# A change to a kernel

A Trainium2 kernel in raw Bass. Each change is traced through the code before it is run; then its result is given, and at the end why.

## The inputs

From the reference program:

~~~python
D_MODEL = 1024
BATCH = 1
SEQ = 256
DEPTH = 2
MOBA_HEADS = 8
MOBA_HEAD_DIM = 64
MOBA_WIDTH = MOBA_HEADS * MOBA_HEAD_DIM
MOBA_BLOCK = 256
MOBA_TOPK = 3
ROPE_THETA = 10000.0
RET_HEADS = 4
RET_QK_DIM = 128
RET_V_DIM = 256
RET_QK_WIDTH = RET_HEADS * RET_QK_DIM
RET_V_WIDTH = RET_HEADS * RET_V_DIM
RET_CHUNK = 256
PEER_N_KEYS = 128
PEER_N_EXPERTS = PEER_N_KEYS * PEER_N_KEYS
PEER_HEADS = 8
PEER_KEY_DIM = 256
PEER_TOPK = 16
PEER_TOKEN_CHUNK = 128
DN_ALPHA = (2.0 * DEPTH) ** 0.25
DN_BETA = (8.0 * DEPTH) ** -0.25
LN_EPS = 1e-5
NEG = -1e30
IN_SIZES = (MOBA_WIDTH, MOBA_WIDTH, MOBA_WIDTH, RET_QK_WIDTH, RET_QK_WIDTH, RET_V_WIDTH, RET_V_WIDTH, D_MODEL, D_MODEL)
IN_WIDTH = sum(IN_SIZES)
SPLIT_POINTS = tuple(int(v) for v in np.cumsum(IN_SIZES)[:-1])
kernel_name = 'hybrid_moba_retnet_peer_deepnorm'
_drawn_inputs = setup_inputs
def setup_inputs(seed: int = 0) -> dict:
    key = jax.random.key(seed)
    ks = jax.random.split(key, 14)
    f32 = jnp.float32
    offsets = np.concatenate([[0], np.cumsum(IN_SIZES)])
    col_scale = np.ones((IN_WIDTH,), np.float32)
    col_scale[offsets[2]:offsets[3]] = DN_BETA
    col_scale[offsets[5]:offsets[6]] = DN_BETA
    x = jax.random.normal(ks[0], (BATCH, SEQ, D_MODEL), f32)
    w_in = jax.random.normal(ks[1], (DEPTH, D_MODEL, IN_WIDTH), f32) * (D_MODEL ** -0.5) * jnp.asarray(col_scale)
    w_moba_out = jax.random.normal(ks[2], (DEPTH, MOBA_WIDTH, D_MODEL), f32) * (MOBA_WIDTH ** -0.5) * DN_BETA
    w_ret_out = jax.random.normal(ks[3], (DEPTH, RET_V_WIDTH, D_MODEL), f32) * (RET_V_WIDTH ** -0.5) * DN_BETA
    w_out = jax.random.normal(ks[4], (DEPTH, D_MODEL, D_MODEL), f32) * (D_MODEL ** -0.5) * DN_BETA
    ln1_g = 1.0 + 0.02 * jax.random.normal(ks[5], (DEPTH, D_MODEL), f32)
    ln1_b = 0.02 * jax.random.normal(ks[6], (DEPTH, D_MODEL), f32)
    peer_w_query = jax.random.normal(ks[7], (DEPTH, D_MODEL, PEER_HEADS * PEER_KEY_DIM), f32) * (D_MODEL ** -0.5)
    peer_sub_keys = jax.random.normal(ks[8], (DEPTH, 2, PEER_N_KEYS, PEER_KEY_DIM // 2), f32) * ((PEER_KEY_DIM // 2) ** -0.5)
    peer_u = jax.random.normal(ks[9], (DEPTH, PEER_N_EXPERTS, D_MODEL), f32) * (D_MODEL ** -0.5)
    peer_v = jax.random.normal(ks[10], (DEPTH, PEER_N_EXPERTS, D_MODEL), f32) * DN_BETA
    ln2_g = 1.0 + 0.02 * jax.random.normal(ks[11], (DEPTH, D_MODEL), f32)
    ln2_b = 0.02 * jax.random.normal(ks[12], (DEPTH, D_MODEL), f32)
    return {'x': x, 'w_in': w_in, 'w_moba_out': w_moba_out, 'w_ret_out': w_ret_out, 'w_out': w_out,
            'ln1_g': ln1_g, 'ln1_b': ln1_b, 'peer_w_query': peer_w_query, 'peer_sub_keys': peer_sub_keys,
            'peer_u': peer_u, 'peer_v': peer_v, 'ln2_g': ln2_g, 'ln2_b': ln2_b}
def setup_inputs(seed=0):
    import zlib
    import numpy as np
    out = dict(_drawn_inputs(seed))
    spreads = {}
    factors = {}
    for name, (base, spread) in spreads.items():
        noise = np.random.default_rng([zlib.crc32(name.encode()), seed]).standard_normal(out[name].shape)
        drawn = base * np.exp(spread * noise) if base else spread * noise
        out[name] = __import__('jax').numpy.asarray(drawn.astype(out[name].dtype))
    for name, factor in factors.items():
        out[name] = (out[name] * factor).astype(out[name].dtype)
    return out
~~~

## The kernel

This version passes the check below. Parts that the changes do not touch are left out, as marked.

~~~python
from contextlib import ExitStack
import concourse.bass as bass
from concourse import mybir
F32 = mybir.dt.float32
I32 = mybir.dt.int32
U32 = mybir.dt.uint32
ALU = mybir.AluOpType
ACT = mybir.ActivationFunctionType
AX_X = mybir.AxisListType.X
P = 128
D = 1024
KD = D // P
SEQ = 256
NT = SEQ // P
DEPTH = 2
IN_WIDTH = 6656
BLK = 512
MH, MD = 8, 64
RH, RK, RV = 4, 128, 256
PH, PK, NKEY, NSEL = 8, 128, 128, 16
NEXP = NKEY * NKEY
ALPHA = (2.0 * DEPTH) ** 0.25
EPS = 1e-5
SCALE = MD ** -0.5
GELU_C = 0.7978845608028654
GELU_A = 0.044715
LOWEST = -3.0e38
HEADS = NT * PH
UNITS = ([("in", n) for n in range(IN_WIDTH // BLK)]
         + [("moba", 0), ("ret", 0), ("moba", 1), ("ret", 1), ("out", 0), ("out", 1), ("keys", 0)]
         + [("query", n) for n in range(4)])
W_RING = 3
UNIT = KD * BLK
assert len(UNITS) % W_RING == 0
U_RING = 8
DIAGS = 4
IDX_BUFS = 3
assert (HEADS - 1) % IDX_BUFS == 0
D_FILLS = ([(b, t) for b in ("q_a", "k_a", "q_r") for t in range(NT)]
           + [("s0", g) for g in range(2)] + [("s1", g) for g in range(4)]
           + [("k_r", t) for t in range(NT)]
           + [("sc0", g) for g in range(2)] + [("sc1", g) for g in range(2)]
           + [(b, t) for b in ("g_r0", "g_r1") for t in range(NT)]
           + [("ya", t) for t in range(NT)]
           + [("yr", t, g) for t in range(NT) for g in range(2)]
           + [("br", hf, w, g) for hf in range(2) for g in range(2) for w in range(2)]
           + [("mix", hf, t) for hf in range(2) for t in range(NT)])
A_FILLS = ([("xT", t, g) for t in range(NT) for g in range(2)]
           + [("v_a", t) for t in range(NT)]
           + [(b, t) for b in ("qaT", "kaT") for t in range(NT)]
# ... lines 51 to 57 left out
ND, NA = len(D_FILLS), len(A_FILLS)
assert ND % 4 == 0 and NA % 4 == 0
CONSTS = {}
# ... lines 61 to 65 left out
N_CONST = _at
def build(nc, x, w_in, w_moba_out, w_ret_out, w_out, ln1_g, ln1_b, peer_w_query, peer_sub_keys,
          peer_u, peer_v, ln2_g, ln2_b, consts, out):
    ctx = ExitStack()
    with ctx:
        def sb(name, cols, dt=F32):
            return ctx.enter_context(nc.sbuf_tensor(name, [P, cols], dt))
        def sem(name):
            return ctx.enter_context(nc.semaphore(name))
        const_sb = sb("const_sb", N_CONST)
# ... lines 76 to 84 left out
        t512 = sb("t512", BLK)
        small = sb("small", 512)
        def const(name):
            o, w = CONSTS[name]
            return const_sb[:, o:o + w]
        ident, alpha_i, mask = const("ident"), const("alpha_i"), const("mask")
# ... lines 91 to 96 left out
        def cut(whole, sizes):
            at, parts = 0, []
            for s in sizes:
                parts.append(whole[:, at:at + s])
                at += s
            assert at <= whole.shape[-1]
            return parts
        va, vr, gr, gT, p0, p1, pT0, pT1 = cut(
            arena, (NT * 512, NT * D, NT * D, 2 * KD * SEQ, MH * P, MH * SEQ, MH * SEQ, MH * P))
# ... lines 106 to 108 left out
        gT = gT.rearrange("p (k s) -> p k s", s=SEQ)
# ... lines 110 to 114 left out
        xs = x_sb[:, :].rearrange("p (t n) -> p t n", t=NT)
        xT = xT_sb[:, :].rearrange("p (k s) -> p k s", k=KD)
        mergedT = merged_sb[:, :].rearrange("p (k s) -> p k s", k=KD)
# ... lines 118 to 120 left out
        yaT = ya_sb[:, :].rearrange("p (c s) -> p c s", s=SEQ)
        yrT = yr_sb[:, :].rearrange("p (c s) -> p c s", s=SEQ)
# ... lines 123 to 126 left out
        qT_ring, key_T, diags, cur, cur2 = cut(merged_sb, (2 * SEQ, 2 * NKEY, DIAGS * P, 2 * NKEY, 2 * NKEY))
        qT_ring = qT_ring.rearrange("p (r s) -> p r s", r=2)
        key_T = key_T.rearrange("p (q k) -> p q k", q=2)
# ... lines 130 to 138 left out
        stats = stats.rearrange("p (n c) -> p n c", c=6)
        mv = mv.rearrange("p (n c) -> p n c", c=2)
# ... lines 141 to 148 left out
        banks = ctx.enter_context(nc.psum_tensor("banks", [P, 8, BLK], F32))
        acc = banks[:, 4:6, :]
        x_ps = banks[:, 6:8, :].rearrange("p a n -> p (a n)")
        def d_bank(*name):
            return banks[:, D_FILLS.index(name) % 4, :]
        def a_bank(*name):
            return banks[:, 4 + A_FILLS.index(name) % 4, :]
        const_in = sem("const_in")
        lnp_in = sem("lnp_in")
        w_in_sem = [sem(f"w_arrived{s}") for s in range(W_RING)]
        w_used = sem("w_used")
        d_full, d_used = sem("d_full"), sem("d_used")
        a_full, a_used = sem("a_full"), sem("a_used")
# ... lines 162 to 166 left out
        q_full, q_used = sem("q_full"), sem("q_used")
        s_full, s_used = sem("s_full"), sem("s_used")
# ... lines 169 to 184 left out
        v_flat = peer_v.rearrange("l e d -> (l e) d")
        def unit(kind, n):
            k = UNITS.index((kind, n))
            tile = w_ring[:, (k % W_RING) * UNIT:(k % W_RING + 1) * UNIT]
            if kind == "moba":
                return tile[:, 0:4 * BLK].rearrange("p (k n) -> p k n", k=4)
            if kind == "keys":
                return tile[:, 0:2 * PK].rearrange("p (q d) -> p q d", q=2)
            return tile.rearrange("p (k n) -> p k n", k=KD)
        def rot_slot(src, t):
            return {"q_a": 0, "k_a": 2, "q_r": 0, "k_r": 2}[src] + t
        def head_of(t, g, c):
            return g + 2 * c if t == 0 else 4 * (g // 2) + g % 2 + 2 * c
        block = ctx.enter_context(nc.Block())
        @block.sync
        def _(sp):
            sp.dma_start(xs, x[0].rearrange("(t p) n -> p t n", p=P)).then_inc(const_in, 16)
            sp.dma_start(const_sb[:, :], consts).then_inc(const_in, 16)
            with sp.Fori(0, DEPTH) as l:
                for k, (kind, n) in enumerate(UNITS):
                    cols = slice(n * BLK, (n + 1) * BLK)
                    if kind == "keys":
                        src = peer_sub_keys[l].rearrange("q k d -> k q d")
                    else:
                        w = {"in": w_in, "moba": w_moba_out, "ret": w_ret_out, "out": w_out,
                             "query": peer_w_query}[kind]
                        src = w[l, :, cols].rearrange("(k p) n -> p k n", p=P)
                    sp.wait_ge(w_used, l * len(UNITS) + k + 1)
                    sp.dma_start(unit(kind, n), src).then_inc(w_in_sem[k % W_RING], 16)
            for t in range(NT):
                sp.wait_ge(ln2_done, NT * (DEPTH - 1) + t + 2)
                sp.dma_start(out[0, t * P:(t + 1) * P, :], xs[:, t, :]).then_inc(out_done, 16)
            sp.wait_ge(out_done, 16 * NT)
        @block.gpsimd
        def _(pool):
            def u_gather(i, b, j):
                pool.wait_ge(u_used, i * NSEL + j + 1)
                pool.sem_inc(order, 1)
                pool.indirect_dma_start(u_rows[:, j % U_RING, :], None, u_flat,
                                        bass.IndirectOffsetOnAxis(ap=idx[b][:, j:j + 1], axis=0)
                                        ).then_inc(u_in[j % U_RING], 16)
            def v_gather(i, b, j):
                pool.wait_ge(v_used, i * NSEL + j + 1)
                pool.sem_inc(order, 1)
                pool.indirect_dma_start(v_rows[:, j % U_RING, :], None, v_flat,
                                        bass.IndirectOffsetOnAxis(ap=idx[b][:, j:j + 1], axis=0)
                                        ).then_inc(v_in[j % U_RING], 16)
            def take(i, b):
                pool.wait_ge(sel_done, i + 1)
                pool.sem_inc(order, 1)
                pool.tensor_copy(idx[b], idx_next).then_inc(idx_moved, 1)
                pool.wait_ge(idx_moved, i + 1)
                pool.sem_inc(idx_taken, 1)
            with pool.Fori(0, DEPTH) as l:
                take(l * HEADS, 0)
                for j in range(NSEL):
                    u_gather(l * HEADS, 0, j)
                with pool.Fori(1, HEADS, IDX_BUFS) as h:
                    for step in range(IDX_BUFS):
                        b = (1 + step) % IDX_BUFS
                        i = l * HEADS + h + step
                        take(i, b)
                        for j in range(NSEL):
                            u_gather(i, b, j)
                            v_gather(i - 1, (b - 1) % IDX_BUFS, j)
                for j in range(NSEL):
                    v_gather(l * HEADS + HEADS - 1, (HEADS - 1) % IDX_BUFS, j)
        @block.tensor
        def _(pe):
# ... lines 254 to 256 left out
            with pe.Fori(0, DEPTH) as l:
                def unit_in(kind, n):
                    k = UNITS.index((kind, n))
                    pe.wait_ge(w_in_sem[k % W_RING], l * (16 * len(UNITS) // W_RING) + 16 * (k // W_RING + 1))
                    return unit(kind, n)
                def d_start(*name):
                    pe.wait_ge(d_used, l * ND + D_FILLS.index(name) + 1)
                    return d_bank(*name)
                def a_start(*name):
                    pe.wait_ge(a_used, l * NA + A_FILLS.index(name) + 1)
                    return a_bank(*name)
                def d_ready(*name):
                    pe.wait_ge(d_used, l * ND + D_FILLS.index(name) + 5)
                def a_ready(*name):
                    pe.wait_ge(a_used, l * NA + A_FILLS.index(name) + 5)
                def transposes(tiles, bank):
                    for c, tile in enumerate(tiles):
                        last = pe.transpose(bank[:, c * P:(c + 1) * P], tile, ident)
                    return last
# ... lines 276 to 283 left out
                def block_(kind, n, name):
                    w = unit_in("in", n)
                    start, full = (d_start, d_full) if kind == "d" else (a_start, a_full)
                    for t in range(NT):
                        bank = start(name, t)
                        for k in range(KD):
                            last = pe.matmul(bank, xT[:, k, t * P:(t + 1) * P], w[:, k, :],
                                             start=(k == 0), stop=(k == KD - 1))
                        last.then_inc(full, 1)
                    pe.wait_ge(full, fills(full, name))
                    pe.sem_inc(w_used, 1)
                def fills(full, name):
                    if full is d_full:
                        return l * ND + D_FILLS.index((name, NT - 1)) + 1
                    return l * NA + A_FILLS.index((name, NT - 1)) + 1
                def qk_transposes(src, dst):
                    for t in range(NT):
                        d_ready(src, t)
                        bank = a_start(dst, t)
                        r = rot_slot(src, t)
                        transposes([rot[:, r, c * P:(c + 1) * P] for c in range(4)], bank).then_inc(a_full, 1)
# ... lines 305 to 381 left out
                for b in range(4):
                    w = unit_in("in", 9 + b)
                    for g in range(2):
# ... lines 385 to 390 left out
                        last.then_inc(a_full, 1)
                    pe.wait_ge(a_full, l * NA + A_FILLS.index(("gate", b, 1)) + 1)
                    pe.sem_inc(w_used, 1)
                d_ready("yr", 1, 1)
# ... lines 395 to 398 left out
                                   bank).then_inc(a_full, 1)
                a_ready("yrT", 1, 1)
                for hf in range(2):
                    wm, wr = unit_in("moba", hf), unit_in("ret", hf)
                    for g in range(2):
                        for which, (w, y, kk) in enumerate(((wm, yaT, 4), (wr, yrT, KD))):
                            bank = d_start("br", hf, g, which)
                            for c in range(2):
                                col = (2 * g + c) * P
                                for k in range(kk):
                                    last = pe.matmul(bank[:, c * SEQ:(c + 1) * SEQ], w[:, k, col:col + P],
                                                     y[:, k, :], start=(k == 0), stop=(k == kk - 1))
                            last.then_inc(d_full, 1)
                    pe.wait_ge(d_full, l * ND + D_FILLS.index(("br", hf, 1, 1)) + 1)
                    pe.sem_inc(w_used, 2)
                d_ready("br", 1, 1, 1)
                for hf in range(2):
                    w = unit_in("out", hf)
                    for t in range(NT):
                        bank = d_start("mix", hf, t)
                        for k in range(KD):
                            last = pe.matmul(bank, mergedT[:, k, t * P:(t + 1) * P], w[:, k, :],
                                             start=(k == 0), stop=(k == KD - 1))
                        last.then_inc(d_full, 1)
                    pe.wait_ge(d_full, l * ND + D_FILLS.index(("mix", hf, 1)) + 1)
                    pe.sem_inc(w_used, 1)
                for t in range(NT):
                    pe.wait_ge(ln1_done, l * NT + t + 1)
                    for g in range(2):
                        bank = a_start("x1T", t, g)
                        transposes([xs[:, t, (4 * g + c) * P:(4 * g + c + 1) * P] for c in range(4)],
                                   bank).then_inc(a_full, 1)
                nq = 2 + 2 * PH
                keys = unit_in("keys", 0)
                for q in range(2):
                    pe.wait_ge(q_used, l * nq + q + 1)
                    pe.transpose(banks[:, q, 0:NKEY], keys[:, q, :], ident).then_inc(q_full, 1)
                pe.wait_ge(q_full, l * nq + 2)
                pe.sem_inc(w_used, 1)
                a_ready("x1T", 1, 1)
                def queries(hp):
                    w = unit_in("query", hp // 4)
                    pe.wait_ge(q_used, l * nq + 2 + hp + 1)
                    for k in range(KD):
                        last = pe.matmul(banks[:, hp % 2, 0:SEQ], w[:, k, (hp % 4) * P:(hp % 4 + 1) * P],
                                         xT[:, k, :], start=(k == 0), stop=(k == KD - 1))
                    last.then_inc(q_full, 1)
                    if hp % 4 == 3:
                        pe.wait_ge(q_full, l * nq + 2 + hp + 1)
                        pe.sem_inc(w_used, 1)
                def head_scores(hp):
                    pe.wait_ge(q_used, l * nq + 2 + hp + 3)
                    pe.wait_ge(s_used, l * (2 * PH + 2) + hp + 1)
                    for c in range(NT):
                        last = pe.matmul(banks[:, 2 + hp % 2, c * NKEY:(c + 1) * NKEY],
                                         qT_ring[:, hp % 2, c * P:(c + 1) * P], key_T[:, hp % 2, :],
                                         start=True, stop=True)
                    last.then_inc(s_full, 1)
                for hp in range(2 * PH):
                    queries(hp)
                    if hp >= 1:
                        head_scores(hp - 1)
                head_scores(2 * PH - 1)
                for c in range(NT):
                    pe.wait_ge(acc_free, l * NT + c + 1)
                    for hf in range(2):
                        pe.matmul(acc[:, hf, :], alpha_i, xs[:, c, hf * BLK:(hf + 1) * BLK], start=True, stop=False)
                    def sum_head(i, closes=False):
                        for j in range(NSEL):
                            pe.wait_ge(diag_done, i * NSEL + j + 2)
                            pe.wait_ge(v_in[j % U_RING], i * (16 * NSEL // U_RING) + 16 * (j // U_RING + 1))
                            for hf in range(2):
                                last = pe.matmul(acc[:, hf, :], diags[:, j % DIAGS, :],
                                                 v_rows[:, j % U_RING, hf * BLK:(hf + 1) * BLK],
                                                 start=False, stop=closes and j == NSEL - 1)
                            last.then_inc(v_used, 1)
# ... lines 475 to 478 left out
        def _(act):
# ... lines 480 to 482 left out
            act.sem_inc(fexp_done, 1)
            act.sem_inc(diag_done, 1)
            act.wait_ge(const_in, 32)
            with act.Fori(0, DEPTH) as l:
                def a_wait(*name):
                    act.wait_ge(a_full, l * NA + A_FILLS.index(name) + 1)
                    return a_bank(*name)
                def copy(dst, src, sem_):
                    act.activation(dst, src, ACT.Copy).then_inc(sem_, 1)
                def four(bank):
                    return bank.rearrange("p (c s) -> p c s", c=4)
                act.wait_ge(ln2_done, l * NT + 1)
                for n, prm in enumerate((ln1_g, ln1_b, ln2_g, ln2_b)):
                    act.dma_start(lnp[:, n, :], prm[l].partition_broadcast(P)).then_inc(lnp_in, 16)
                for t in range(NT):
                    for g in range(2):
                        copy(xT[:, 4 * g:4 * g + 4, t * P:(t + 1) * P], four(a_wait("xT", t, g)), a_used)
                for t in range(NT):
                    copy(va[:, t, :], a_wait("v_a", t), a_used)
                for dst, name in ((qaT, "qaT"), (kaT, "kaT")):
                    for t in range(NT):
                        copy(dst[:, :, t * P:(t + 1) * P], four(a_wait(name, t)), a_used)
                for t, p in ((0, p0), (1, p1)):
                    act.wait_ge(max_ready, l * NT + t + 1)
# ... lines 507 to 512 left out
                for dst, name in ((qrT, "qrT"), (krT, "krT")):
                    for t in range(NT):
                        copy(dst[:, :, t * P:(t + 1) * P], four(a_wait(name, t)), a_used)
                for g in range(2):
                    copy(pT0[:, 4 * g:4 * g + 4, 0:P], four(a_wait("pT0", g)), a_used)
                for g in range(4):
                    bank = four(a_wait("pT1", g))
                    act.activation(pT0[:, 2 * g:2 * g + 2, P:SEQ], bank[:, 0::2, :], ACT.Copy)
                    copy(pT1[:, 2 * g:2 * g + 2, :], bank[:, 1::2, :], a_used)
                for hf in range(2):
                    for t in range(NT):
                        act.wait_ge(d_full, l * ND + D_FILLS.index((f"g_r{hf}", t)) + 1)
                        act.activation(gr[:, t, hf * BLK:(hf + 1) * BLK], d_bank(f"g_r{hf}", t), ACT.Tanh,
                                       scale=0.5).then_inc(th_ready, 1)
                for t in range(NT):
                    for g in range(2):
                        copy(yaT[:, 2 * g:2 * g + 2, t * P:(t + 1) * P],
                             four(a_wait("yaT", t, g))[:, 0:2, :], a_used)
                for b in range(4):
                    for g in range(2):
                        bank = a_wait("gate", b, g)
                        act.activation(gT[:, 4 * b + 2 * g:4 * b + 2 * g + 2, :],
                                       bank.rearrange("p (c s) -> p c s", c=2), ACT.Tanh,
                                       scale=0.5).then_inc(a_used, 1)
                for name, dst in (("yrT", yrT), ("x1T", xT)):
                    for t in range(NT):
                        for g in range(2):
                            copy(dst[:, 4 * g:4 * g + 4, t * P:(t + 1) * P], four(a_wait(name, t, g)), a_used)
                nq = 2 + 2 * PH
                for q in range(2):
                    act.wait_ge(q_full, l * nq + q + 1)
                    copy(key_T[:, q, :], banks[:, q, 0:NKEY], q_used)
                by_head = scores.rearrange("p (c h k) -> p c h k", c=NT, k=NKEY)
                def query_out(hp):
                    act.wait_ge(q_full, l * nq + 2 + hp + 1)
                    if hp >= 2:
                        act.wait_ge(s_full, l * 2 * PH + hp - 1)
                    copy(qT_ring[:, hp % 2, :], banks[:, hp % 2, 0:SEQ], q_used)
                def scores_out(hp):
                    act.wait_ge(s_full, l * 2 * PH + hp + 1)
                    copy(by_head[:, :, hp, :],
                         banks[:, 2 + hp % 2, 0:NT * NKEY].rearrange("p (c k) -> p c k", c=NT), s_used)
                for hp in range(2 * PH):
                    query_out(hp)
                    if hp >= 1:
                        scores_out(hp - 1)
                scores_out(2 * PH - 1)
                act.drain().then_inc(s_used, 2)
                def final_exp(i):
                    act.wait_ge(sel_done, i + 1)
                    act.activation(gexp, fs, ACT.Exp, bias=negmax[:, 0:1], accum_out=gsum).then_inc(fexp_done, 1)
                def tanh_of(i):
                    act.wait_ge(pre_done, i + 1)
                    act.activation(hth, hx, ACT.Tanh, scale=GELU_C).then_inc(tanh_done, 1)
                def diagonals(i):
                    for j in range(NSEL):
                        act.wait_ge(v_used, i * NSEL + j + 1 + U_RING - DIAGS)
                        act.activation(diags[:, j % DIAGS, :], ident, ACT.Copy,
                                       scale=wts[:, j:j + 1]).then_inc(diag_done, 1)
                final_exp(l * HEADS)
                with act.Fori(0, HEADS - 1) as h:
                    i = l * HEADS + h
                    tanh_of(i)
# ... lines 576 to 583 left out
        def _(dve):
            def settle():
                dve.drain()
            def rsqrt(n, eps, gain):
                v, y, t = nv[:, 0:n], ny[:, 0:n], nt[:, 0:n]
                settle()
                dve.tensor_scalar(v, mv[:, 0:n, 1], eps, None, ALU.add)
                settle()
                dve.tensor_scalar(t.bitcast(I32), v.bitcast(I32), 1, None, ALU.logical_shift_right)
                settle()
                dve.tensor_scalar(y.bitcast(I32), t.bitcast(I32), -1.0, float(0x5F3759DF), ALU.mult, ALU.add)
                settle()
                for step in range(3):
                    dve.tensor_tensor(t, y, y, ALU.mult)
                    settle()
                    dve.tensor_tensor(t, t, v, ALU.mult)
                    settle()
                    g = gain if step == 2 else 1.0
                    dve.tensor_scalar(t, t, -0.5 * g, 1.5 * g, ALU.mult, ALU.add)
                    settle()
                    dve.tensor_tensor(y, y, t, ALU.mult)
                    settle()
# ... lines 606 to 608 left out
            dve.sem_inc(u_used, U_RING)
            dve.sem_inc(acc_free, 1)
            dve.sem_inc(idx_taken, 1)
            dve.wait_ge(const_in, 32)
            with dve.Fori(0, DEPTH) as l:
                def d_wait(*name):
                    dve.wait_ge(d_full, l * ND + D_FILLS.index(name) + 1)
                    return d_bank(*name)
                def rope(src, t, heads, view, cos, sin):
                    bank = d_wait(src, t)
                    o = rot[:, rot_slot(src, t), :]
                    n = BLK // heads
# ... lines 621 to 628 left out
                    settle()
                    dve.tensor_tensor(o, o, t512[:, :], ALU.add).then_inc(d_used, 1)
                    settle()
                def halves(a, half):
                    n = a.shape[-1] // 2
                    return a[:, :, half * n:(half + 1) * n]
                def pairs(a, half):
                    return a[:, :, half::2]
# ... lines 637 to 688 left out
                for t in range(NT):
                    for h in range(RH):
# ... lines 691 to 698 left out
                        if h % 2:
                            done.then_inc(d_used, 1)
                            settle()
                dve.wait_ge(a_used, l * NA + A_FILLS.index(("gate", 3, 1)) + 5)
                dve.wait_ge(a_full, l * NA + A_FILLS.index(("krT", 1)) + 1)
                for hf in range(2):
                    for g in range(2):
                        c = 4 * hf + 2 * g
                        o = mergedT[:, c:c + 2, :]
                        o2 = t512[:, :].rearrange("p (c s) -> p c s", c=2)
                        a = d_wait("br", hf, g, 0).rearrange("p (c s) -> p c s", c=2)
                        dve.scalar_tensor_tensor(o, gT[:, c:c + 2, :], 1.0, a, ALU.add, ALU.mult).then_inc(d_used, 1)
                        b = d_wait("br", hf, g, 1).rearrange("p (c s) -> p c s", c=2)
                        dve.scalar_tensor_tensor(o2, gT[:, KD + c:KD + c + 2, :], 1.0, b, ALU.add, ALU.mult)
                        settle()
                        dve.tensor_tensor(o, o, o2, ALU.add).then_inc(d_used, 1)
                        settle()
                for hf in range(2):
                    for t in range(NT):
                        o = xs[:, t, hf * BLK:(hf + 1) * BLK]
                        dve.scalar_tensor_tensor(o, o, 2.0 * ALPHA, d_wait("mix", hf, t), ALU.mult,
                                                 ALU.add).then_inc(d_used, 1)
                settle()
                for t in range(NT):
                    for hf in range(2):
                        dve.bn_stats(stats[:, 2 * t + hf, :], xs[:, t, hf * BLK:(hf + 1) * BLK])
                settle()
                for t in range(NT):
                    dve.bn_aggr(mv[:, t, :], stats[:, 2 * t:2 * t + 2, :])
                rsqrt(NT, 4.0 * EPS, 1.0)
                dve.wait_ge(lnp_in, 64 * l + 64)
                for t in range(NT):
                    o = xs[:, t, :]
                    dve.tensor_scalar(o, o, mv[:, t, 0:1], ny[:, t:t + 1], ALU.subtract, ALU.mult)
                    settle()
                    dve.tensor_tensor(o, o, lnp[:, 0, :], ALU.mult)
                    settle()
                    dve.tensor_tensor(o, o, lnp[:, 1, :], ALU.add).then_inc(ln1_done, 1)
                settle()
                def select(i, h, fresh=False):
                    if fresh:
                        dve.wait_ge(s_used, l * (2 * PH + 2) + 2 * h + 4)
                    dve.tensor_copy(cur.rearrange("p q k -> p (q k)"), scores[:, bass.ds(h * 2 * NKEY, 2 * NKEY)])
                    settle()
                    for q in range(2):
                        dve.max(top[:, q, 0:8], cur[:, q, :])
                    settle()
                    for q in range(2):
                        dve.max_index(tidx[:, q, 0:8], top[:, q, 0:8], cur[:, q, :])
                        dve.match_replace(cur2[:, q, :], top[:, q, 0:8], cur[:, q, :], LOWEST)
                    settle()
                    for q in range(2):
                        dve.max(top[:, q, 8:16], cur2[:, q, :])
                    settle()
                    for q in range(2):
                        dve.max_index(tidx[:, q, 8:16], top[:, q, 8:16], cur2[:, q, :])
                    pair = [P, NSEL, NSEL]
                    dve.tensor_tensor(cand.rearrange("p (a b) -> p a b", a=NSEL),
                                      top[:, 0, :].unsqueeze(2).to_broadcast(pair),
                                      top[:, 1, :].unsqueeze(1).to_broadcast(pair), ALU.add)
                    settle()
                    dve.wait_ge(fexp_done, i + 1)
                    dve.tensor_copy(tidxf, tidx)
                    dve.max(fs[:, 0:8], cand)
                    settle()
                    dve.max_index(pos[:, 0:8], fs[:, 0:8], cand)
                    dve.match_replace(cand2, fs[:, 0:8], cand, LOWEST)
                    settle()
                    dve.max(fs[:, 8:16], cand2)
                    dve.tensor_scalar(negmax[:, 0:1], fs[:, 0:1], -1.0, None, ALU.mult)
                    settle()
                    dve.max_index(pos[:, 8:16], fs[:, 8:16], cand2)
                    settle()
                    dve.tensor_scalar(pos2[:, 0, :], pos, 4, None, ALU.logical_shift_right)
                    dve.tensor_scalar(pos2[:, 1, :], pos, NSEL - 1, None, ALU.bitwise_and)
                    settle()
                    dve.tensor_copy(posf, pos2)
                    settle()
                    for q in range(2):
                        dve.tensor_tensor(onehot4[:, q, :, :], posf[:, q, :].unsqueeze(2).to_broadcast(pair),
                                          iota.unsqueeze(1).to_broadcast(pair), ALU.is_equal)
                    settle()
                    for q in range(2):
                        dve.tensor_tensor(onehot4[:, q, :, :], onehot4[:, q, :, :],
                                          tidxf[:, q, :].unsqueeze(1).to_broadcast(pair), ALU.mult)
                    settle()
                    dve.tensor_reduce(picked, onehot4, AX_X, ALU.add)
                    settle()
                    dve.tensor_scalar(picked[:, 0, :], picked[:, 0, :], float(NKEY), lbase, ALU.mult, ALU.add)
                    settle()
                    dve.wait_ge(idx_taken, i + 1)
                    dve.tensor_tensor(idx_next, picked[:, 0, :], picked[:, 1, :], ALU.add).then_inc(sel_done, 1)
                def dots(i):
                    for j in range(NSEL):
                        dve.wait_ge(u_in[j % U_RING], i * (16 * NSEL // U_RING) + 16 * (j // U_RING + 1))
                        row = u_rows[:, j % U_RING, :]
                        dve.tensor_tensor_reduce(out=row, in0=row, in1=x_ps, scale=1.0, scalar=0.0, op0=ALU.mult,
                                                 op1=ALU.add, accum_out=hd[:, j:j + 1]).then_inc(u_used, 1)
                    settle()
                def weights(i):
                    dve.tensor_tensor(hx, hd, hd, ALU.mult)
                    dve.wait_ge(fexp_done, i + 2)
                    dve.reciprocal(ginv, gsum)
                    settle()
                    dve.tensor_scalar(hx, hx, GELU_A, 1.0, ALU.mult, ALU.add)
                    dve.tensor_scalar(gh, gexp, ginv, 0.5, ALU.mult, ALU.mult)
                    settle()
                    dve.tensor_tensor(hx, hx, hd, ALU.mult).then_inc(pre_done, 1)
                    dve.tensor_tensor(gh, gh, hd, ALU.mult)
                    settle()
                    dve.wait_ge(tanh_done, i + 1)
                    dve.wait_ge(diag_done, i * NSEL + 1)
                    dve.scalar_tensor_tensor(wts, hth, 1.0, gh, ALU.add, ALU.mult).then_inc(wts_done, 1)
                def dot_operand(c):
                    dve.tensor_copy(x_ps, xs[:, c, :])
                    settle()
                def second_norm(c):
                    dve.wait_ge(v_used, (l * HEADS + (c + 1) * PH) * NSEL + U_RING)
                    for hf in range(2):
                        dve.bn_stats(stats[:, hf, :], acc[:, hf, :])
# ... lines 819 to 822 left out
                    dve.tensor_scalar(o, acc.rearrange("p a n -> p (a n)"), mv[:, 0, 0:1], ny[:, 0:1],
                                      ALU.subtract, ALU.mult).then_inc(acc_free, 1)
                    settle()
                    dve.tensor_tensor(o, o, lnp[:, 2, :], ALU.mult)
                    settle()
                    dve.tensor_tensor(o, o, lnp[:, 3, :], ALU.add).then_inc(ln2_done, 1)
                base = l * HEADS
                dve.wait_ge(a_used, l * NA + NA + 4)
                dot_operand(0)
                select(base, 0, fresh=True)
                with dve.Fori(0, PH) as h:
                    select(base + h + 1, h + 1, fresh=True)
                    dots(base + h)
                    weights(base + h)
                dot_operand(1)
# ... lines 838 to 854 left out
    def put(name, a):
        o, w = CONSTS[name]
        c[:, o:o + w] = np.asarray(a).reshape(P, w)
# ... lines 858 to 873 left out
def kernel(**inputs):
# ... lines 875 to 882 left out
    args = [nc.dram_tensor(n, a.shape, mybir.dt.from_np(a.dtype), kind="ExternalInput").ap()
            for n, a in arrays.items()]
    out = nc.dram_tensor("out", (1, SEQ, D), F32, kind="ExternalOutput").ap()
# ... lines 886 to 888 left out
~~~

## The check

Each version is built for the chip and then run in the instruction-level simulator with its race detector on. The run must end, and the outputs must be finite and agree with the reference within bounds. A version can fail by a data race, a semaphore race, a deadlock, NaN or inf, wrong values, a read of memory that it has not written, or a refusal by the build. The simulator fills memory that was never written with NaN and refuses most reads of bytes that still belong to an earlier tile.

## Change 1, to the kernel above

~~~diff
--- before.py
+++ after.py
@@ -34,6 +34,9 @@
 assert len(UNITS) % W_RING == 0
 U_RING = 8
 DIAGS = 4
+QUERY_STEPS = ([(hp, (0,)) for hp in range(4)] + [(hp, (1,)) for hp in range(4)]
+               + [(hp, (0, 1)) for hp in range(4, 2 * PH)])
+FIRST_EXP = 9
 IDX_BUFS = 3
 assert (HEADS - 1) % IDX_BUFS == 0
 D_FILLS = ([(b, t) for b in ("q_a", "k_a", "q_r") for t in range(NT)]
@@ -43,8 +46,8 @@
            + [(b, t) for b in ("g_r0", "g_r1") for t in range(NT)]
            + [("ya", t) for t in range(NT)]
            + [("yr", t, g) for t in range(NT) for g in range(2)]
-           + [("br", hf, w, g) for hf in range(2) for g in range(2) for w in range(2)]
-           + [("mix", hf, t) for hf in range(2) for t in range(NT)])
+           + [("br", hf, w, g) for hf in range(2) for w in range(2) for g in range(2)]
+           + [("mix", hf, t) for t in range(NT) for hf in range(2)])
 A_FILLS = ([("xT", t, g) for t in range(NT) for g in range(2)]
            + [("v_a", t) for t in range(NT)]
            + [(b, t) for b in ("qaT", "kaT") for t in range(NT)]
@@ -154,6 +157,7 @@
         def a_bank(*name):
             return banks[:, 4 + A_FILLS.index(name) % 4, :]
         const_in = sem("const_in")
+        tables_in = sem("tables_in")
         lnp_in = sem("lnp_in")
         w_in_sem = [sem(f"w_arrived{s}") for s in range(W_RING)]
         w_used = sem("w_used")
@@ -199,7 +203,7 @@
         @block.sync
         def _(sp):
             sp.dma_start(xs, x[0].rearrange("(t p) n -> p t n", p=P)).then_inc(const_in, 16)
-            sp.dma_start(const_sb[:, :], consts).then_inc(const_in, 16)
+            sp.dma_start(ident, consts[:, 0:P]).then_inc(const_in, 16)
             with sp.Fori(0, DEPTH) as l:
                 for k, (kind, n) in enumerate(UNITS):
                     cols = slice(n * BLK, (n + 1) * BLK)
@@ -399,66 +403,75 @@
                                    bank).then_inc(a_full, 1)
                 a_ready("yrT", 1, 1)
                 for hf in range(2):
-                    wm, wr = unit_in("moba", hf), unit_in("ret", hf)
-                    for g in range(2):
-                        for which, (w, y, kk) in enumerate(((wm, yaT, 4), (wr, yrT, KD))):
-                            bank = d_start("br", hf, g, which)
+                    for which, (kind, y, kk) in enumerate((("moba", yaT, 4), ("ret", yrT, KD))):
+                        w = unit_in(kind, hf)
+                        for g in range(2):
+                            bank = d_start("br", hf, which, g)
                             for c in range(2):
                                 col = (2 * g + c) * P
                                 for k in range(kk):
                                     last = pe.matmul(bank[:, c * SEQ:(c + 1) * SEQ], w[:, k, col:col + P],
                                                      y[:, k, :], start=(k == 0), stop=(k == kk - 1))
                             last.then_inc(d_full, 1)
-                    pe.wait_ge(d_full, l * ND + D_FILLS.index(("br", hf, 1, 1)) + 1)
-                    pe.sem_inc(w_used, 2)
+                        pe.wait_ge(d_full, l * ND + D_FILLS.index(("br", hf, which, 1)) + 1)
+                        pe.sem_inc(w_used, 1)
                 d_ready("br", 1, 1, 1)
-                for hf in range(2):
-                    w = unit_in("out", hf)
-                    for t in range(NT):
+                w_halves = [unit_in("out", hf) for hf in range(2)]
+                for t in range(NT):
+                    for hf in range(2):
                         bank = d_start("mix", hf, t)
                         for k in range(KD):
-                            last = pe.matmul(bank, mergedT[:, k, t * P:(t + 1) * P], w[:, k, :],
+                            last = pe.matmul(bank, mergedT[:, k, t * P:(t + 1) * P], w_halves[hf][:, k, :],
                                              start=(k == 0), stop=(k == KD - 1))
                         last.then_inc(d_full, 1)
-                    pe.wait_ge(d_full, l * ND + D_FILLS.index(("mix", hf, 1)) + 1)
-                    pe.sem_inc(w_used, 1)
-                for t in range(NT):
+                        if t == NT - 1:
+                            pe.wait_ge(d_full, l * ND + D_FILLS.index(("mix", hf, t)) + 1)
+                            pe.sem_inc(w_used, 1)
+                def x1_transposes(t):
                     pe.wait_ge(ln1_done, l * NT + t + 1)
                     for g in range(2):
                         bank = a_start("x1T", t, g)
                         transposes([xs[:, t, (4 * g + c) * P:(4 * g + c + 1) * P] for c in range(4)],
                                    bank).then_inc(a_full, 1)
-                nq = 2 + 2 * PH
+                    a_ready("x1T", t, 1)
+                nq, ns = 2 + len(QUERY_STEPS), len(QUERY_STEPS)
+                x1_transposes(0)
                 keys = unit_in("keys", 0)
                 for q in range(2):
                     pe.wait_ge(q_used, l * nq + q + 1)
                     pe.transpose(banks[:, q, 0:NKEY], keys[:, q, :], ident).then_inc(q_full, 1)
                 pe.wait_ge(q_full, l * nq + 2)
                 pe.sem_inc(w_used, 1)
-                a_ready("x1T", 1, 1)
-                def queries(hp):
+                def queries(n):
+                    hp, chunks = QUERY_STEPS[n]
+                    tok = slice(chunks[0] * P, (chunks[-1] + 1) * P)
                     w = unit_in("query", hp // 4)
-                    pe.wait_ge(q_used, l * nq + 2 + hp + 1)
+                    pe.wait_ge(q_used, l * nq + 2 + n + 1)
                     for k in range(KD):
-                        last = pe.matmul(banks[:, hp % 2, 0:SEQ], w[:, k, (hp % 4) * P:(hp % 4 + 1) * P],
-                                         xT[:, k, :], start=(k == 0), stop=(k == KD - 1))
+                        last = pe.matmul(banks[:, n % 2, tok], w[:, k, (hp % 4) * P:(hp % 4 + 1) * P],
+                                         xT[:, k, tok], start=(k == 0), stop=(k == KD - 1))
                     last.then_inc(q_full, 1)
-                    if hp % 4 == 3:
-                        pe.wait_ge(q_full, l * nq + 2 + hp + 1)
+                    if hp % 4 == 3 and chunks[-1] == NT - 1:
+                        pe.wait_ge(q_full, l * nq + 2 + n + 1)
                         pe.sem_inc(w_used, 1)
-                def head_scores(hp):
-                    pe.wait_ge(q_used, l * nq + 2 + hp + 3)
-                    pe.wait_ge(s_used, l * (2 * PH + 2) + hp + 1)
-                    for c in range(NT):
-                        last = pe.matmul(banks[:, 2 + hp % 2, c * NKEY:(c + 1) * NKEY],
-                                         qT_ring[:, hp % 2, c * P:(c + 1) * P], key_T[:, hp % 2, :],
+                def head_scores(n):
+                    hp, chunks = QUERY_STEPS[n]
+                    pe.wait_ge(q_used, l * nq + 2 + n + 3)
+                    pe.wait_ge(s_used, l * (ns + 2) + n + 1)
+                    for c in chunks:
+                        last = pe.matmul(banks[:, 2 + n % 2, c * NKEY:(c + 1) * NKEY],
+                                         qT_ring[:, n % 2, c * P:(c + 1) * P], key_T[:, hp % 2, :],
                                          start=True, stop=True)
                     last.then_inc(s_full, 1)
-                for hp in range(2 * PH):
-                    queries(hp)
-                    if hp >= 1:
-                        head_scores(hp - 1)
-                head_scores(2 * PH - 1)
+                for n, (hp, chunks) in enumerate(QUERY_STEPS):
+                    if n == 4:
+                        x1_transposes(1)
+                    queries(n)
+                    if n == 1:
+                        d_ready("mix", 1, 1)
+                    if n >= 1:
+                        head_scores(n - 1)
+                head_scores(ns - 1)
                 for c in range(NT):
                     pe.wait_ge(acc_free, l * NT + c + 1)
                     for hf in range(2):
@@ -483,6 +496,7 @@
             act.sem_inc(fexp_done, 1)
             act.sem_inc(diag_done, 1)
             act.wait_ge(const_in, 32)
+            act.dma_start(const_sb[:, P:], consts[:, P:]).then_inc(tables_in, 16)
             with act.Fori(0, DEPTH) as l:
                 def a_wait(*name):
                     act.wait_ge(a_full, l * NA + A_FILLS.index(name) + 1)
@@ -534,30 +548,30 @@
                         act.activation(gT[:, 4 * b + 2 * g:4 * b + 2 * g + 2, :],
                                        bank.rearrange("p (c s) -> p c s", c=2), ACT.Tanh,
                                        scale=0.5).then_inc(a_used, 1)
-                for name, dst in (("yrT", yrT), ("x1T", xT)):
-                    for t in range(NT):
-                        for g in range(2):
-                            copy(dst[:, 4 * g:4 * g + 4, t * P:(t + 1) * P], four(a_wait(name, t, g)), a_used)
-                nq = 2 + 2 * PH
+                def transposed(name, dst, t):
+                    for g in range(2):
+                        copy(dst[:, 4 * g:4 * g + 4, t * P:(t + 1) * P], four(a_wait(name, t, g)), a_used)
+                for t in range(NT):
+                    transposed("yrT", yrT, t)
+                nq, ns = 2 + len(QUERY_STEPS), len(QUERY_STEPS)
+                transposed("x1T", xT, 0)
                 for q in range(2):
                     act.wait_ge(q_full, l * nq + q + 1)
                     copy(key_T[:, q, :], banks[:, q, 0:NKEY], q_used)
                 by_head = scores.rearrange("p (c h k) -> p c h k", c=NT, k=NKEY)
-                def query_out(hp):
-                    act.wait_ge(q_full, l * nq + 2 + hp + 1)
-                    if hp >= 2:
-                        act.wait_ge(s_full, l * 2 * PH + hp - 1)
-                    copy(qT_ring[:, hp % 2, :], banks[:, hp % 2, 0:SEQ], q_used)
-                def scores_out(hp):
-                    act.wait_ge(s_full, l * 2 * PH + hp + 1)
-                    copy(by_head[:, :, hp, :],
-                         banks[:, 2 + hp % 2, 0:NT * NKEY].rearrange("p (c k) -> p c k", c=NT), s_used)
-                for hp in range(2 * PH):
-                    query_out(hp)
-                    if hp >= 1:
-                        scores_out(hp - 1)
-                scores_out(2 * PH - 1)
-                act.drain().then_inc(s_used, 2)
+                def query_out(n):
+                    chunks = QUERY_STEPS[n][1]
+                    tok = slice(chunks[0] * P, (chunks[-1] + 1) * P)
+                    act.wait_ge(q_full, l * nq + 2 + n + 1)
+                    if n >= 2:
+                        act.wait_ge(s_full, l * ns + n - 1)
+                    copy(qT_ring[:, n % 2, tok], banks[:, n % 2, tok], q_used)
+                def scores_out(n):
+                    hp, chunks = QUERY_STEPS[n]
+                    cs = slice(chunks[0], chunks[-1] + 1)
+                    act.wait_ge(s_full, l * ns + n + 1)
+                    copy(by_head[:, cs, hp, :],
+                         banks[:, 2 + n % 2, 0:NT * NKEY].rearrange("p (c k) -> p c k", c=NT)[:, cs, :], s_used)
                 def final_exp(i):
                     act.wait_ge(sel_done, i + 1)
                     act.activation(gexp, fs, ACT.Exp, bias=negmax[:, 0:1], accum_out=gsum).then_inc(fexp_done, 1)
@@ -569,7 +583,16 @@
                         act.wait_ge(v_used, i * NSEL + j + 1 + U_RING - DIAGS)
                         act.activation(diags[:, j % DIAGS, :], ident, ACT.Copy,
                                        scale=wts[:, j:j + 1]).then_inc(diag_done, 1)
-                final_exp(l * HEADS)
+                for n in range(ns):
+                    if n == 4:
+                        transposed("x1T", xT, 1)
+                    query_out(n)
+                    if n >= 1:
+                        scores_out(n - 1)
+                    if n == FIRST_EXP:
+                        final_exp(l * HEADS)
+                scores_out(ns - 1)
+                act.drain().then_inc(s_used, 2)
                 with act.Fori(0, HEADS - 1) as h:
                     i = l * HEADS + h
                     tanh_of(i)
@@ -609,6 +632,7 @@
             dve.sem_inc(u_used, U_RING)
             dve.sem_inc(acc_free, 1)
             dve.sem_inc(idx_taken, 1)
+            dve.wait_ge(tables_in, 16)
             dve.wait_ge(const_in, 32)
             with dve.Fori(0, DEPTH) as l:
                 def d_wait(*name):
@@ -702,42 +726,41 @@
                 dve.wait_ge(a_used, l * NA + A_FILLS.index(("gate", 3, 1)) + 5)
                 dve.wait_ge(a_full, l * NA + A_FILLS.index(("krT", 1)) + 1)
                 for hf in range(2):
-                    for g in range(2):
-                        c = 4 * hf + 2 * g
-                        o = mergedT[:, c:c + 2, :]
-                        o2 = t512[:, :].rearrange("p (c s) -> p c s", c=2)
-                        a = d_wait("br", hf, g, 0).rearrange("p (c s) -> p c s", c=2)
-                        dve.scalar_tensor_tensor(o, gT[:, c:c + 2, :], 1.0, a, ALU.add, ALU.mult).then_inc(d_used, 1)
-                        b = d_wait("br", hf, g, 1).rearrange("p (c s) -> p c s", c=2)
-                        dve.scalar_tensor_tensor(o2, gT[:, KD + c:KD + c + 2, :], 1.0, b, ALU.add, ALU.mult)
-                        settle()
-                        dve.tensor_tensor(o, o, o2, ALU.add).then_inc(d_used, 1)
-                        settle()
-                for hf in range(2):
-                    for t in range(NT):
+                    for which in range(2):
+                        for g in range(2):
+                            c = 4 * hf + 2 * g
+                            o = mergedT[:, c:c + 2, :]
+                            b = d_wait("br", hf, which, g).rearrange("p (c s) -> p c s", c=2)
+                            gate = gT[:, KD * which + c:KD * which + c + 2, :]
+                            if which == 0:
+                                dve.scalar_tensor_tensor(o, gate, 1.0, b, ALU.add, ALU.mult).then_inc(d_used, 1)
+                            else:
+                                o2 = t512[:, :].rearrange("p (c s) -> p c s", c=2)
+                                dve.scalar_tensor_tensor(o2, gate, 1.0, b, ALU.add, ALU.mult)
+                                settle()
+                                dve.tensor_tensor(o, o, o2, ALU.add).then_inc(d_used, 1)
+                                settle()
+                dve.wait_ge(lnp_in, 64 * l + 64)
+                for t in range(NT):
+                    for hf in range(2):
                         o = xs[:, t, hf * BLK:(hf + 1) * BLK]
                         dve.scalar_tensor_tensor(o, o, 2.0 * ALPHA, d_wait("mix", hf, t), ALU.mult,
                                                  ALU.add).then_inc(d_used, 1)
-                settle()
-                for t in range(NT):
-                    for hf in range(2):
-                        dve.bn_stats(stats[:, 2 * t + hf, :], xs[:, t, hf * BLK:(hf + 1) * BLK])
-                settle()
-                for t in range(NT):
-                    dve.bn_aggr(mv[:, t, :], stats[:, 2 * t:2 * t + 2, :])
-                rsqrt(NT, 4.0 * EPS, 1.0)
-                dve.wait_ge(lnp_in, 64 * l + 64)
-                for t in range(NT):
+                        settle()
+                        dve.bn_stats(stats[:, hf, :], o)
+                    settle()
+                    dve.bn_aggr(mv[:, 0, :], stats[:, 0:2, :])
+                    rsqrt(1, 4.0 * EPS, 1.0)
                     o = xs[:, t, :]
-                    dve.tensor_scalar(o, o, mv[:, t, 0:1], ny[:, t:t + 1], ALU.subtract, ALU.mult)
+                    dve.tensor_scalar(o, o, mv[:, 0, 0:1], ny[:, 0:1], ALU.subtract, ALU.mult)
                     settle()
                     dve.tensor_tensor(o, o, lnp[:, 0, :], ALU.mult)
                     settle()
                     dve.tensor_tensor(o, o, lnp[:, 1, :], ALU.add).then_inc(ln1_done, 1)
                 settle()
-                def select(i, h, fresh=False):
-                    if fresh:
-                        dve.wait_ge(s_used, l * (2 * PH + 2) + 2 * h + 4)
+                def select(i, h, fresh=None):
+                    if fresh is not None:
+                        dve.wait_ge(s_used, l * (len(QUERY_STEPS) + 2) + fresh)
                     dve.tensor_copy(cur.rearrange("p q k -> p (q k)"), scores[:, bass.ds(h * 2 * NKEY, 2 * NKEY)])
                     settle()
                     for q in range(2):
@@ -827,11 +850,14 @@
                     settle()
                     dve.tensor_tensor(o, o, lnp[:, 3, :], ALU.add).then_inc(ln2_done, 1)
                 base = l * HEADS
+                select(base, 0, fresh=4)
                 dve.wait_ge(a_used, l * NA + NA + 4)
                 dot_operand(0)
-                select(base, 0, fresh=True)
-                with dve.Fori(0, PH) as h:
-                    select(base + h + 1, h + 1, fresh=True)
+                select(base + 1, 1, fresh=6)
+                dots(base)
+                weights(base)
+                with dve.Fori(1, PH) as h:
+                    select(base + h + 1, h + 1, fresh=2 * h + 10)
                     dots(base + h)
                     weights(base + h)
                 dot_operand(1)
~~~

### Trace

1. Inventory, in diff order.
- `QUERY_STEPS` (4+4+12 = 20 entries) and `FIRST_EXP = 9` are added.
- `D_FILLS`: the "br" and "mix" orders change; ND is unchanged.
- New semaphore `tables_in`. The sp queue loads only `ident`, and the act queue loads `const_sb[:, P:]`.
- PE "br": loops hf/which/g, with one `w_used` per unit. PE "mix": t outer, both "out" units held.
- PE: `x1_transposes(t)` is split, the query and score loops run over 20 steps, and `d_ready("mix",1,1)` sits at n==1.
- ACT: x1T copies are split, `query_out`/`scores_out` go per step, `final_exp(l*HEADS)` moves inside at n==9, and the drain still gives `s_used` 2.
- DVE: waits on `tables_in`; br and mix reordered; layer norm 1 done per t; `select(base,0)` before `dot_operand(0)`; first trip of the loop peeled; new `fresh` counts.

2. Constants. `const_in` still receives 16+16, from xs and ident, so `wait_ge(const_in, 32)` needs both. ACT then issues the table DMA, +16 on `tables_in`, its only increment. The Trainium skill's page on DMA says only the full 16 means that the data landed, and DVE waits for exactly 16. Could PE read `alpha_i` early? `acc_free` starts at 1 before the `tables_in` wait, so that wait proves nothing. Program order does: PE has already passed `ln1_done`, which DVE increments after `tables_in`. Any mask read on PE after a `d_ready` is ordered likewise. The offset of ident in `CONSTS` is left out; `consts[:, 0:P]` needs it to be 0. ACT's printed use is ident only, covered by `const_in`.

3. Fill order of br. New list for hf=0, base B: (0,0,0)=B, (0,0,1)=B+1, (0,1,0)=B+2, (0,1,1)=B+3, the names being hf,which,g. PE calls `d_start("br", hf, which, g)` in that order, and DVE waits in that order. For index m PE needs `d_used` of m+1 with an initial 4, so fill m-4 was consumed. The old list disagreed with its issue order, (0,0,1) then having index 2: the second PE fill took bank B+2 and DVE merely waited one fill longer, so the old version was still safe. `d_ready("br",1,1,1)` is the last br fill in the new list, so it covers all of mergedT.

4. DVE br. With which=0, `o` is written for g=0 and g=1 with no settle between, at different columns. With which=1, g=0, `o2` is written, `settle()` follows, then `o` is read: the drain covers both `o` writes and `o2`. The next `o2` write comes after another settle. `KD*which+c` gives gate rows 0..7 and 8..15, as before.

5. Weight ring. Units: in 0–12, moba0 13, ret0 14, moba1 15, ret1 16, out0 17, out1 18, keys 19, query 20–23. Loading unit k needs w_used k+1; with the ring's initial 3 (that line is left out) units 0..k-3 must be free. Holding 17 and 18 together: 18 needs 15 freed, and it was at moba1. Keys 19 needs 16 freed. Query 20 needs out0, released at t=1, hf=0. PE waits on the matching `d_full` before each release, mix (0,1) then (1,1). No cycle.

6. Mix fills. They are the last four and ND%4==0: (0,0) bank 0, (1,0) bank 1, (0,1) bank 2, (1,1) bank 3. PE and DVE both run t outer, hf inner. DVE for t=0: scale-add, settle, bn_stats, settle, bn_aggr, `rsqrt(1,...)` beginning and ending with settle, then normalise with `mv[:,0]` and `ny[:,0:1]`. At t=1 those small tiles are rewritten after settles. The `lnp_in` wait moved ahead of mix; ACT issues those DMAs at the top of the layer, so nothing circular arises.

7. Does a key transpose hit a bank DVE still reads? Keys go to banks 0 and 1 after `ln1_done` for t=0, which DVE gives after settling its reads of 0 and 1. DVE may then read banks 2 and 3 for t=1; these are different banks, which the Trainium skill's PSUM page allows. The first write of bank 2 is `head_scores(0)` at n=1, after `d_ready("mix",1,1)`: `d_used` (l+1)*ND+4, meaning every fill consumed. Closed.

8. Merged aliases. `qT_ring`, `key_T` and `cur` lie in merged_sb, which the mix matmuls read. The `key_T` copy waits for `q_full`, raised after PE waited on the last mix `d_full`. DVE writes `cur` after its own d_wait on mix (1,1). TensorE matmuls complete in order, by the skill's tensor engine page, so the final count covers t=0 too.

9. x1T banks. NA%4==0; assuming x1T closes the partly left out list, as the wait `NA + 4` implies, t=0 uses banks 4,5 and t=1 uses 6,7. `dot_operand(0)` writes 6,7 only after `a_used` l*NA+NA+4, when all are copied. PE reads xT columns 0:128 in steps 0–3 while ACT writes 128:256 at n==4: disjoint. PE step 4 follows `a_ready("x1T",1,1)`.

10. Query counts. nq=22, ns=20. `queries(n)` waits q_used 2+n+1; with initial 2 that is n+1 consumed items, so the former user of bank n%2 is out. `head_scores(n)` waits 2+n+3, meaning both keys and step n copied. ACT's `s_full` wait of n-1 frees ring slot n%2. Query unit 20 serves n=0..7 and is released at n=7 (hp 3, chunk 1), not at n=3. n=11, 15, 19 release 21, 22, 23.

11. Score counts. `s_used`: initial 2, +20, drain +2, so 24 after layer 0. Layer 1, n=0 waits 22+1=23, met by the drain at the latest. `fresh=4`: steps 0,1 = hp 0,1 chunk 0, right for head 0. `fresh=6`: hp 2,3 chunk 0, head 1. h=1: 12, ten steps, n=8,9 = hp 4,5, head 2. h=3: 16, hp 8,9, head 4. h=6: 22, all 20, head 7. h=7: 24, including the drain; head index 8 is chunk 1, hp 0,1, from n=4,5.

12. Single-chunk shapes. n=5: tok=128:256, matmul into bank 1 columns 128:256, copy to `qT_ring[:,1,128:256]`, scores at columns 128:256, `by_head[:, 1:2, 1, :]` from `[:, 1:2, :]`; both are [128,1,128]. Stale halves are never read, since `chunks` limits every reader.

13. Can `final_exp` at n==9 deadlock? It waits for sel_done from `select(base,0)`, which needs s_used 4 (ACT steps 0,1, already done), fexp_done base+1 (met by the previous layer or the initial 1) and idx_taken base+1. Before that DVE needs only the mix fills. Then DVE waits for x1T t=1, copied by ACT at n==4, before n==9. `select(base+1)` waits fexp_done base+2 before it overwrites `fs`, `cand` and `negmax`, so final_exp's operands hold still. `weights(base)` waits for tanh, which ACT reaches after step 19; the steps after n==9 need PE, ACT and sp only. No cycle.

14. Gathers. Pool's take starts perhaps earlier, but only after sel_done, once DVE has passed all of layer norm 1. In layer 1, `take(16,0)` reuses idx[0] of head 15; DVE reached there only after v_used covered those rows. `dots(base)` outside the loop uses the same counters. The tile placements of `scores` and `u_rows` are left out; PE had already finished the branch and mix reads by then.

15. Weighing. No fault found. The riskiest new access is the score write into banks 2 and 3 while layer norm 1 of t=1 may be running, closed by `d_ready("mix", 1, 1)` at n == 1. Next is the early `final_exp`, closed by the fexp_done wait in `select`. Residual risk lies in the ident offset and unseen aliases. The forecast is a pass.

Verdict before the run: it passes the check (chance of passing: 90 in 100).

### Result

The version passed the check.

## Why change 1 passed

A near version failed with a data race:

~~~text
PsumBankConflict: PSUM bank conflict (core 0): PE WRITE(banks) and the earlier DVE READ(banks) both use PSUM bank 0, partitions 0-31, and nothing orders them: the earlier instruction is DVE instruction #112 and engine PE is only synchronized with DVE instructions through #111.
[cut]
~~~

From that version to this one:

~~~diff
--- before.py
+++ after.py
@@ -436,4 +436,5 @@
                     a_ready("x1T", t, 1)
                 nq, ns = 2 + len(QUERY_STEPS), len(QUERY_STEPS)
+                x1_transposes(0)
                 keys = unit_in("keys", 0)
                 for q in range(2):
@@ -463,9 +464,10 @@
                                          start=True, stop=True)
                     last.then_inc(s_full, 1)
-                x1_transposes(0)
                 for n, (hp, chunks) in enumerate(QUERY_STEPS):
                     if n == 4:
                         x1_transposes(1)
                     queries(n)
+                    if n == 1:
+                        d_ready("mix", 1, 1)
                     if n >= 1:
                         head_scores(n - 1)
@@ -553,4 +555,5 @@
                     transposed("yrT", yrT, t)
                 nq, ns = 2 + len(QUERY_STEPS), len(QUERY_STEPS)
+                transposed("x1T", xT, 0)
                 for q in range(2):
                     act.wait_ge(q_full, l * nq + q + 1)
@@ -581,5 +584,4 @@
                         act.activation(diags[:, j % DIAGS, :], ident, ACT.Copy,
                                        scale=wts[:, j:j + 1]).then_inc(diag_done, 1)
-                transposed("x1T", xT, 0)
                 for n in range(ns):
                     if n == 4:
~~~

The easiest break is reuse of the mix banks by the next phase. The key transposes write `banks[:, q, 0:NKEY]`, banks 0 and 1, guarded only by `q_used`, which DVE never increments in the printed lines. With t outer, those banks hold mix (0,0) and (1,0).

What orders them is `x1_transposes(0)` before the keys: its `pe.wait_ge(ln1_done, l * NT + t + 1)` returns only after DVE has consumed both fills and normalised t=0. The ACT copy `transposed("x1T", xT, 0)` stands before the key copies too, so `a_ready("x1T", t, 1)` can be met.

The near version had `x1_transposes(0)` after the keys. PE's latest wait on DVE was then the one on the br fills, which fits "only synchronized with DVE instructions through #111". DVE #112 is likely the mix (0,0) read of bank 0, and the PE write likely the first key transpose.

Banks 2 and 3 hold the t=1 fills; `d_ready("mix", 1, 1)` at `n == 1` orders them before `head_scores(0)`. Dropping that line alone is not run. The original kernel waited for both `ln1_done` values before the keys. The rule comes from the message and the PSUM page: two engines on one bank and quadrant need an order.

On a chip. No chip run of this version is shown, and a pass in the simulator leaves that open.

The trace in hindsight. The forecast was right. Step 7 decided it: it orders banks 0 and 1 by `ln1_done` and banks 2 and 3 by `d_ready`, two of the places where the near version differs.
Step 13, "before it overwrites `fs`, `cand` and `negmax`": `cand` is written before `dve.wait_ge(fexp_done, i + 1)`; only `fs` and `negmax` come after. Harmless, since `final_exp` does not read `cand`.
Step 13, "DVE needs only the mix fills": it also waits for `lnp_in` at 64 * l + 64, which ACT's earlier DMAs meet.
Steps 2, 5, 9, 10, 11 and 14 rest partly on left-out lines: the ident offset, initial counts, the tail of `A_FILLS`, tile aliases. The pass settles these for the simulator.

To carry over. When a reorder changes which PSUM banks a phase leaves in use, check each first write of the next phase, bank by bank, for a wait that covers the other engine's last read; the wait on `q_used`, which DVE never increments, does not supply it here.
